# A change to a kernel

A Trainium2 kernel in raw Bass. Each change is traced through the code before it is run; then its result is given, and at the end why.

## The inputs

From the reference program:

~~~python
D_MODEL = 1024
BATCH = 1
SEQ = 1024
DEPTH = 1
DEC_BATCH = 8
DEC_SEQ = 8
PAST_LEN = 2048
PAGE_SIZE = 128
MIX_WIDTH = D_MODEL
DA_WIDTH = MIX_WIDTH // 2
DA_HEAD_DIM = 64
DA_HEADS = DA_WIDTH // (2 * DA_HEAD_DIM)
HG_WIDTH = MIX_WIDTH - DA_WIDTH
HG_EXPAND = 128
HG_HEADS = HG_WIDTH // HG_EXPAND
HG_DV = HG_WIDTH // HG_HEADS
HG_CHUNK = 64
Q_BLOCK = 128
N_GROUPS = 4
EXPERTS_PER_GROUP = 4
N_EXPERTS = N_GROUPS * EXPERTS_PER_GROUP
TOP_K_INNER = 2
EXPERT_FF = D_MODEL // 4
IN_COLS = 3 * DA_WIDTH + 4 * HG_WIDTH
EPS = 1e-6
NEG_INF = -1e30
kernel_name = "hymba_diffattn_hgrn2_hiermoe_step"
~~~

The reference program's inputs, by name, type and shape:

~~~text
x_prompt: float32 [1, 1024, 1024]
x_sample: float32 [8, 8, 1024]
cache_k: float32 [1, 160, 128, 4, 128]
cache_v: float32 [1, 160, 128, 4, 128]
state_hgrn: float32 [1, 8, 4, 128, 128]
page_table: int32 [8, 16]
norm1_w: float32 [1, 1024]
w_in: float32 [1, 1024, 3584]
q_norm_w: float32 [1, 64]
k_norm_w: float32 [1, 64]
lambda_q1: float32 [1, 64]
lambda_k1: float32 [1, 64]
lambda_q2: float32 [1, 64]
lambda_k2: float32 [1, 64]
subln_w: float32 [1, 128]
hg_lb: float32 [2, 512]
hg_norm_w: float32 [1, 128]
w_out: float32 [1, 1024, 1024]
norm2_w: float32 [1, 1024]
w_router_grp: float32 [1, 1024, 4]
b_router_grp: float32 [1, 4]
w_router_exp: float32 [1, 1024, 16]
b_router_exp: float32 [1, 16]
w_gate: float32 [1, 16, 1024, 256]
w_up: float32 [1, 16, 1024, 256]
w_down: float32 [1, 16, 256, 1024]
~~~

## The kernel

This version passes the check below. Parts that the changes do not touch are left out, as marked.

~~~python
from contextlib import ExitStack
import concourse.bass as bass
from concourse import mybir
F32 = mybir.dt.float32
I32 = mybir.dt.int32
U8 = mybir.dt.uint8
ALU = mybir.AluOpType
ACT = mybir.ActivationFunctionType
AX = mybir.AxisListType
D = 1024
KD = D // 128
SEQ = 1024
NT = SEQ // 128
DB, DS = 8, 8
NS = DB * DS
TOK = SEQ + NS
TILES = NT + 1
GROUPS = [(0, 384), (384, 384), (768, 320)]
HEADS = 4
PAGE = 128
PAGES = 16
PG = 4
NPG = PAGES // PG
NE, NG, EG = 16, 4, 4
# ... lines 25 to 37 left out
class Steps:
    def __init__(self, eng, sem):
        self.eng, self.sem, self.n, self.turn, self.per = eng, sem, 0, 0, 0
    def __call__(self, ins):
        ins.then_inc(self.sem, 1)
        self.n += 1
    def wait(self):
        self.eng.wait_ge(self.sem, self.turn * self.per + self.n)
    def begin(self, turn, per):
        self.turn, self.per, self.start = turn, per, self.n
# ... lines 48 to 58 left out
        sb = lambda n, s, dt=F32: ctx.enter_context(nc.sbuf_tensor(n, s, dt))
        m.ident = sb("ident", [128, 128])
# ... lines 61 to 80 left out
        m.ps = ctx.enter_context(nc.psum_tensor("ps", [128, 8, 512], F32))
# ... lines 82 to 99 left out
    sb = lambda n, s, dt=F32: ctx.enter_context(nc.sbuf_tensor(n, s, dt))
    made = []
    def sem(n):
        made.append(ctx.enter_context(nc.semaphore(n)))
        return made[-1]
    sem.made = made
# ... lines 106 to 111 left out
def norm_phase(nc, a, m):
    with ExitStack() as ctx:
        sb, sem = scope(nc, ctx)
# ... lines 115 to 150 left out
        def _(pool):
# ... lines 152 to 156 left out
            step.wait()
# ... lines 158 to 161 left out
            step.wait()
            step(pool.memset(m.halves[0:64, 0:64], 1.0 / 64))
            step.wait()
            step(pool.memset(m.halves[64:128, 64:128], 1.0 / 64))
            step.wait()
        POOL_ALL = 11
        @block.sync
        def _(sp):
# ... lines 170 to 185 left out
        def _(act):
            step = Steps(act, act_step)
            def scale_tile(t, u, n, turn):
                act.wait_ge(x_in[u], turn * 16 + 16)
                step(act.activation(junk[0:n, :], xb[0:n, u, :], ACT.Square, accum_out=ss[0:n, u:u + 1]))
                step.wait()
                step(act.activation(rs[0:n, u:u + 1], ss[0:n, u:u + 1], ACT.Ln, scale=1.0 / D, bias=m.eps[0:n, :]))
                step.wait()
                step(act.activation(rs[0:n, u:u + 1], rs[0:n, u:u + 1], ACT.Exp, scale=-0.5))
                step.wait()
                if not isinstance(t, int) or t >= 2:
                    act.wait_ge(transposed, (t - 1) * 2)
                act.activation(xs[0:n, u, :], xb[0:n, u, :], ACT.Copy, scale=rs[0:n, u:u + 1]).then_inc(xs_ready, 1)
# ... lines 199 to 212 left out
        def _(pe):
# ... lines 214 to 231 left out
        def _(dve):
# ... lines 233 to 240 left out
            step.wait()
# ... lines 242 to 244 left out
            step.wait()
            dve.sem_inc(small, 1)
# ... lines 247 to 260 left out
            step.wait()
            step(dve.tensor_scalar(m.coef[:, 1:2], prod[:, 0, 0:1], LAM_INIT, None, ALU.subtract))
            step(dve.reciprocal(hm[:, :], hs[:, :]))
            step.wait()
            step(dve.tensor_tensor(m.lb[:, :], hb[:, 0, :], hm[:, :], ALU.mult))
            step.wait()
            step(dve.tensor_scalar(m.lb1[:, :], m.lb[:, :], -1.0, 1.0, ALU.mult, ALU.add))
            step.wait()
def attention_phase(nc, a, out, m):
    w_in_d = a.w_in[0, :, :].rearrange("(k p) c -> p k c", p=128)
    with ExitStack() as ctx:
        sb, sem = scope(nc, ctx)
# ... lines 273 to 277 left out
        P = sb("a_P", [128, 2, SEQ])
        A = sb("a_A", [128, SEQ])
        AT = sb("a_AT", [128, SEQ])
# ... lines 281 to 294 left out
        kt_done, kt_ready = sem("a_kt_done"), sem("a_kt_ready")
        stored = sem("a_stored")
        saved = sem("a_saved")
        scored, max_ready, exp_done = sem("a_scored"), sem("a_max_ready"), sem("a_exp_done")
        a_ready, at_done, at_ready, av_done = sem("a_a_ready"), sem("a_at_done"), sem("a_at_ready"), sem("a_av_done")
# ... lines 300 to 306 left out
        def _(sp):
# ... lines 308 to 311 left out
            sp.sem_inc(stored, 1)
            with sp.Fori(0, HEADS) as h:
                for n, w in enumerate((wq, wk, wv)):
                    sp.wait_ge(projected[n] if n < 2 else v8_done, h + 1)
                    sp.dma_start(w[:, :, :], w_in_d[:, :, bass.ds(h * 128 + n * 512, 128)]).then_inc(w_in[n], 16)
# ... lines 317 to 319 left out
                sp.wait_ge(kt_ready, h + 1)
# ... lines 321 to 324 left out
        def _(pool):
            for s in old_sems:
                pool.sem_clear(s)
            pool.sem_inc(saved, 1)
# ... lines 329 to 339 left out
        def _(pe):
# ... lines 341 to 356 left out
            for s in (*projected, v8_done, at_done):
                pe.sem_inc(s, 1)
            with pe.Fori(0, HEADS) as h:
# ... lines 360 to 378 left out
                last.then_inc(kt_done, 1)
                pe.wait_ge(kt_ready, h + 1)
                def score(i):
                    L = (i + 1) * 128
                    for mm in range(2):
                        if i:
                            pe.wait_ge(exp_done, h * 16 + 2 * i - 1 + mm)
                        for c in range(0, L, 512):
                            w0 = min(512, L - c)
                            last = pe.matmul(m.ps[:, 2 * mm + c // 512, 0:w0],
                                             qT[64 * mm:64 * mm + 64, i * 128:i * 128 + 128],
                                             kT[64 * mm:64 * mm + 64, c:c + w0], start=True, stop=True)
                        last.then_inc(scored, 1)
                score(0)
                for i in range(NT):
# ... lines 394 to 396 left out
                    if i:
                        pe.wait_ge(at_ready, h * NT + i)
# ... lines 399 to 401 left out
                    last.then_inc(at_done, 1)
                    pe.wait_ge(at_ready, h * NT + i + 1)
# ... lines 404 to 406 left out
                    last.then_inc(av_done, 1)
# ... lines 408 to 412 left out
        def _(act):
            step = Steps(act, act_step)
            act.sem_inc(o_read, 1)
            load_ln_exp(nc, act)
            with act.Fori(0, HEADS) as h:
                step.begin(h, 2)
                for n, (z, s, banks) in enumerate(((zq, sq, (0, 1, 2)), (zk, sk, (3, 4, 5)))):
                    act.wait_ge(projected[n], h + 1 + 1)
                    for (c0, w0), b in zip(GROUPS, banks):
                        act.activation(z[:, c0:c0 + w0], m.ps[:, b, 0:w0], ACT.Copy)
                        last = act.activation(s[:, c0:c0 + w0], m.ps[:, b, 0:w0], ACT.Square)
                    last.then_inc(squared[n], 1)
                for n, (rr, banks) in enumerate(((rq, (0, 1, 2)), (rk, (3, 4, 5)))):
# ... lines 426 to 431 left out
                def exps(i):
                    L = (i + 1) * 128
                    for mm in range(2):
                        act.wait_ge(max_ready, h * 16 + 2 * i + mm + 1)
                        act.activation(P[:, mm, 0:L], flat[:, 1024 * mm:1024 * mm + L], ACT.Exp,
                                       bias=nmx[:, mm:mm + 1], accum_out=l[:, mm:mm + 1]).then_inc(exp_done, 1)
                exps(0)
                for i in range(NT):
                    act.wait_ge(at_done, h * NT + i + 1 + 1)
                    L = (i + 1) * 128
                    act.activation(AT[:, 0:L], flat[:, 2048:2048 + L], ACT.Copy).then_inc(at_ready, 1)
                    if i + 1 < NT:
                        exps(i + 1)
                act.wait_ge(av_done, h * NT + NT)
                act.wait_ge(head_done, h + 1)
                for g in range(2):
                    step(act.activation(oT[:, g * 512:g * 512 + 512], m.ps[:, 6 + g, :], ACT.Copy))
# ... lines 449 to 458 left out
        def _(dve):
            step = Steps(dve, dve_step)
            dve.sem_inc(head_done, 1)
            with dve.Fori(0, HEADS) as h:
                step.begin(h, 44)
# ... lines 464 to 474 left out
                dve.wait_ge(kt_done, h + 1)
                for g in range(2):
                    step(dve.tensor_copy(kt[:, 4 * g:4 * g + 4, :], m.ps[:, 3 + g, :].rearrange("p (t e) -> p t e", t=4)))
                dve.tensor_copy(kt[0:NS, NT, :], m.ps[0:NS, 5, 0:128]).then_inc(kt_ready, 1)
                def maxes(i):
                    L = (i + 1) * 128
                    for mm in range(2):
                        dve.wait_ge(scored, h * 16 + 2 * i + mm + 1)
                        d = flat[:, 1024 * mm + L - 128:1024 * mm + L]
                        step(dve.tensor_tensor(d, d, m.causal[:, :], ALU.add))
                        step.wait()
# ... lines 486 to 488 left out
                for i in range(NT):
                    L = (i + 1) * 128
                    dve.wait_ge(exp_done, h * 16 + 2 * i + 2)
                    step(dve.reciprocal(r[:, :], l[:, :]))
                    step.wait()
                    step(dve.tensor_tensor(r[:, :], r[:, :], m.coef[:, :], ALU.mult))
                    step.wait()
                    dve.wait_ge(at_done, h * NT + i + 1)
                    step(dve.tensor_scalar(A[:, 0:L], P[:, 0, 0:L], r[:, 0:1], None, ALU.mult))
                    step.wait()
                    dve.scalar_tensor_tensor(A[:, 0:L], P[:, 1, 0:L], r[:, 1:2], A[:, 0:L],
# ... lines 500 to 506 left out
def hgrn_phase(nc, a, out, m):
# ... lines 508 to 512 left out
    with ExitStack() as ctx:
        sb, sem = scope(nc, ctx)
# ... lines 515 to 521 left out
        bmask = sb("h_bmask", [NS, DB])
# ... lines 523 to 525 left out
        E = sb("h_E", [128, 2, TOK])
        X = sb("h_X", [128, 2, TOK])
        AT = sb("h_AT", [128, TILES, 128])
        v = sb("h_v", [128, TILES, 128])
        ket = sb("h_ket", [128, TILES, 128])
        eB = sb("h_eB", [128, NT + DB])
        S = sb("h_S", [128, NT + 1, 128])
        Ss = sb("h_Ss", [128, DB, 128])
        Sn = sb("h_Sn", [128, DB, 128])
        vblk = sb("h_vblk", [NS, DB, 128])
# ... lines 536 to 542 left out
        sub_done, exp_done, x_ready, level_done, level_read = (sem(f"h_{n}") for n in (
            "sub_done", "exp_done", "x_ready", "level_done", "level_read"))
# ... lines 545 to 550 left out
        gate, gate_pool = sem("h_gate"), sem("h_gate_pool")
# ... lines 552 to 563 left out
        def _(sp):
            state = a.state_hgrn[0, :, :, :, :].rearrange("b h k v -> h k b v")
            new = out.hgrn_sample[0, :, :, :, :].rearrange("b h k v -> h k b v")
            sp.sem_inc(stored, 1)
            with sp.Fori(0, HEADS) as h:
                for n in ORDER:
                    sp.wait_ge(v8_done if n == "v" else projected[n], h + 1)
                    sp.dma_start(w[n][:, :, :], w_in_d[:, :, bass.ds(h * 128 + FIRST[n], 128)]).then_inc(w_in[n], 16)
# ... lines 572 to 578 left out
        def _(pool):
# ... lines 580 to 587 left out
            pool.memset(keep[:, SEQ:TOK].rearrange("p (n c) -> p n c", c=DS)[:, :, 0:1], 0.0).then_inc(iota_done, 1)
            with pool.Fori(0, HEADS) as h:
                pool.wait_ge(o_done, h + 1)
                pool.sem_inc(gate_pool, 1)
                pool.memset(AT[:, :, :], 0.0).then_inc(at_zero, 1)
# ... lines 593 to 597 left out
                for lv in range(LEVELS):
                    u = lv % 2
                    pool.wait_ge(exp_done, h * LEVELS + lv + 1)
                    if lv >= 2:
                        pool.wait_ge(level_done, h * NL + lv - 1)
                    ke, _, _ = halves(kk, lv)
                    _, qo, _ = halves(q, lv)
                    ee, eo, _ = halves(E[:, u, :], lv)
                    xe, xo, _ = halves(X[:, u, :], lv)
# ... lines 607 to 609 left out
        def _(pe):
# ... lines 611 to 621 left out
            for s in (*projected.values(), v8_done, o_done):
                pe.sem_inc(s, 1)
            with pe.Fori(0, HEADS) as h:
# ... lines 625 to 640 left out
                for t in range(TILES):
                    last = pe.transpose(flat[0:rows(t), (3072 + t * 128 if t < NT else 2560):(3200 + t * 128 if t < NT else 2688)],
                                        kd[:, cols(t)], m.ident[:, :])
# ... lines 644 to 672 left out
                for t in range(NT):
                    o = flat[:, t * 128:t * 128 + 128]
                    pe.matmul(o, S[:, t, :], qe[:, cols(t)], start=True, stop=False)
                    pe.matmul(o, v[:, t, :], AT[:, t, :], start=False, stop=True)
                for n in range(DB):
                    pe.matmul(m.ps[:, 2, n * DS:n * DS + DS], Ss[:, n, :], qe[:, SEQ + n * DS:SEQ + n * DS + DS],
                              start=(n == 0), stop=False, skip_group_check=True)
                last = pe.matmul(m.ps[:, 2, 0:NS], v[0:NS, NT, :], AT[0:NS, NT, 0:NS], start=False, stop=True,
# ... lines 681 to 687 left out
        def _(act):
            OG = ((0, 0, 512), (1, 512, 512), (2, 1024, NS))
            act.sem_inc(o_read, 1)
            with act.Fori(0, HEADS) as h:
# ... lines 692 to 704 left out
                bs = b[:, SEQ:TOK].rearrange("p (n c) -> p n c", c=DS)[:, :, DS - 1:DS]
                act.activation(eB[:, 0:NT].unsqueeze(2), bp, ACT.Exp)
                act.activation(eB[:, NT:NT + DB].unsqueeze(2), bs, ACT.Exp)
# ... lines 708 to 710 left out
                for lv in range(LEVELS):
                    wd = TOK if lv < SAMPLE_LEVELS else SEQ
                    act.wait_ge(sub_done, h * LEVELS + lv + 1)
                    act.activation(E[:, lv % 2, 0:wd], E[:, lv % 2, 0:wd], ACT.Exp).then_inc(exp_done, 1)
                act.wait_ge(o_done, h + 1 + 1)
                act.wait_ge(head_done, h + 1)
                for bk, s0, n0 in OG:
                    act.activation(oT[:, s0:s0 + n0], m.ps[:, bk, 0:n0], ACT.Copy)
# ... lines 719 to 721 left out
                for bk, (_, s0, n0) in zip((3, 6, 7), OG):
# ... lines 723 to 727 left out
        def _(dve):
# ... lines 729 to 733 left out
            setup.wait()
            setup(dve.tensor_scalar(sh[:, :], si[:, :], 3, None, ALU.logical_shift_right))
            setup.wait()
            setup(dve.tensor_tensor(bmask[:, :], sh[0:NS, 0:DB], ti[0:NS, 0:DB], ALU.is_equal))
            setup.wait()
            for lv in range(LEVELS):
                setup(dve.tensor_scalar(sh[:, :], xi[:, :], lv, None, ALU.logical_shift_right))
                setup.wait()
                setup(dve.scalar_tensor_tensor(mask[:, lv, :], sh[:, :], 1, gt[:, :], ALU.is_equal, ALU.mult))
                setup.wait()
            step = Steps(dve, dve_step)
            dve.sem_inc(head_done, 1)
            dve.sem_inc(mixed, 1)
            with dve.Fori(0, HEADS) as h:
                step.begin(h, 19)
                dve.wait_ge(sig["f"], h + 1)
                step(dve.tensor_scalar(f[:, :], f[:, :], m.lb1[:, bass.ds(h, 1)], m.lb[:, bass.ds(h, 1)], ALU.mult, ALU.add))
                step.wait()
                dve.sem_inc(f_ready, 1)
# ... lines 753 to 756 left out
                for c0, c1, c in ((0, SEQ, 128), (SEQ, TOK, DS)):
# ... lines 758 to 761 left out
                def subs(lv):
# ... lines 763 to 765 left out
                    ee, eo, _ = halves(E[:, lv % 2, :], lv)
                    dve.tensor_tensor(ee, br, be, ALU.subtract)
                    dve.tensor_tensor(eo, bo, br, ALU.subtract).then_inc(sub_done, 1)
                def collect(lv):
                    dve.wait_ge(level_done, h * NL + lv + 1)
                    if lv:
                        dve.wait_ge(level_read, h * NL + lv)
                    dve.sem_inc(gate, 1)
                    u = lv % 2
                    mk = mask[:, lv, :].unsqueeze(1).to_broadcast([128, 4, 128])
                    for g2 in range(2):
                        last = dve.copy_predicated(AT[:, 4 * g2:4 * g2 + 4, :], mk,
                                                   m.ps[:, 2 * u + g2, :].rearrange("p (t n) -> p t n", t=4))
                    if lv in SL:
                        last = dve.copy_predicated(AT[0:NS, NT, 0:NS], mask[0:NS, lv, 0:NS], m.ps[0:NS, 4 + u, 0:NS])
                    last.then_inc(level_read, 1)
# ... lines 782 to 797 left out
                step.wait()
                dve.tensor_tensor(vblk[:, :, :], v[0:NS, NT, :].unsqueeze(1).to_broadcast([NS, DB, 128]),
                                  bmask[:, :].unsqueeze(2).to_broadcast([NS, DB, 128]), ALU.mult).then_inc(v8_ready, 1)
# ... lines 801 to 805 left out
                collect(0)
# ... lines 807 to 810 left out
                for t in range(NT):
                    ins = dve.scalar_tensor_tensor(S[:, t + 1, :], S[:, t, :], eB[:, t:t + 1],
                                                   flat[:, 3072 + t * 128:3200 + t * 128], ALU.mult, ALU.add)
                    step(ins)
                    step.wait()
                dve.sem_inc(s_ready, 1)
                for lv in range(1, NL):
                    collect(lv)
# ... lines 819 to 822 left out
                for n in range(DB):
                    step(dve.scalar_tensor_tensor(Sn[:, n, :], Ss[:, n, :], eB[:, NT + n:NT + n + 1],
                                                  flat[:, 2048 + n * 128:2176 + n * 128], ALU.mult, ALU.add))
                step.wait()
                dve.sem_inc(s_ready, 1)
                dve.wait_ge(ro_ready, h + 1)
                dve.scalar_tensor_tensor(oT[:, :], oT[:, :], m.hgw[:, :], ro[:, :], ALU.mult, ALU.mult).then_inc(head_done, 1)
                dve.wait_ge(head_done, h + 1 + 1)
                dve.tensor_tensor(m.mixT[:, bass.ds(h + HEADS, 1), :].squeeze(1), oT[:, :], g[:, :], ALU.mult).then_inc(mixed, 1)
                step.end(HEADS)
def decode_phase(nc, a, out, m):
    KEYS = PAGES * PAGE
    with ExitStack() as ctx:
        sb, sem = scope(nc, ctx)
        pt = sb("d_pt", [1, DB * PAGES], I32)
        K = sb("d_K", [128, 2, PG, 512])
        V = sb("d_V", [128, 2, PAGES, 512])
        Vn = sb("d_Vn", [DS, 2, 512])
        sN = sb("d_sN", [128, DS])
        KT = sb("d_KT", [128, 2, HEADS, PG * PAGE])
# ... lines 843 to 850 stand in the diff
        C = sb("d_C", [128, 2, 32])
        cmask = sb("d_cmask", [128, DS])
        pr = sb("d_pr", [128, 1], I32)
        tq = sb("d_tq", [128, 1], I32)
        tk = sb("d_tk", [128, DS], I32)
        tqf = sb("d_tqf", [128, 1])
        mx = sb("d_mx", [128, 2])
        nmx = sb("d_nmx", [128, 1])
        l = sb("d_l", [128, 2])
        r = sb("d_r", [128, 1])
        oS = sb("d_oS", [128, HEADS, NS])
        so = sb("d_so", [128, HEADS, NS])
        ro = sb("d_ro", [128, HEADS, NS])
        gate = sem("d_gate")
# ... lines 865 to 877 stand in the diff
        block = ctx.enter_context(nc.Block())
# ... lines 879 to 885 stand in the diff
            with eng.Fori(0, DB // 2 - 1) as i:
                unit(i * 2 + 1, 1, i)
                unit(i * 2 + 2, 0, i)
            unit(DB - 1, 1, DB // 2 - 1)
        @block.sync
        def _(sp):
            sp.dma_start(pt[:, :], a.page_table.rearrange("(o b) n -> o (b n)", o=1)).then_inc(pt_in, 16)
            sp.wait_ge(pt_in, 16)
            def load(b, u, early):
                for g in range(NPG):
                    s = g % 2
                    _, pages = nc.values_load_multi_w_load_instructions(
                        pt[0:1, bass.ds(b * PAGES + g * PG, PG)], engines=[mybir.EngineType.SP], min_val=0,
# ... lines 899 to 905 stand in the diff
                            sp.sem_inc(gate, 1)
                        sp.dma_start(K[:, s, j, :], kc[page, :, :]).then_inc(k_in[s], 16)
                        sp.dma_start(V[:, u, g * PG + j, :], vc[page, :, :]).then_inc(v_in[u], 16)
                sp.dma_start(Vn[:, u, :], out.v_sample[0, b, :, :, :].rearrange("t h e -> t (h e)")).then_inc(v_in[u], 16)
            load(0, 0, True)
            load(1, 1, True)
            with sp.Fori(1, DB // 2) as i:
                for u in range(2):
                    load(i * 2 + u, u, False)
        @block.gpsimd
        def _(pool):
            pool.memset(pat0[:, :], 0.0).then_inc(iota_done, 1)
            pool.memset(pat1[:, :], 0.0).then_inc(iota_done, 1)
            pool.iota(pr[:, :], [[0, 1]], base=0, channel_multiplier=1).then_inc(iota_done, 1)
            pool.iota(tk[:, :], [[1, DS]], base=0, channel_multiplier=0).then_inc(iota_done, 1)
            pool.wait_ge(iota_done, 4)
            for p, base in ((pat0, 0), (pat1, -DS)):
                v = p[:, :].rearrange("p (h t) -> p h t", h=HEADS)
                pool.affine_select(out=v, in_=v, compare_op=ALU.not_equal, fill=1.0, base=base,
# ... lines 925 to 997 stand in the diff
            mean = m.ps[:, 0, 0:HEADS * NS].rearrange("p (h t) -> p h t", h=HEADS)
            act.activation(ro[:, :, :], mean, ACT.Ln, bias=m.eps[:, :]).then_inc(o_read, 1)
            act.wait_ge(o_read, 1)
            act.activation(ro[:, :, :], ro[:, :, :], ACT.Exp, scale=-0.5).then_inc(ro_ready, 1)
        @block.vector
        def _(dve):
            setup = Steps(dve, setup_step)
            dve.wait_ge(iota_done, 6)
            setup(dve.tensor_scalar(tq[:, :], pr[:, :], DS - 1, None, ALU.bitwise_and))
            setup(dve.scalar_tensor_tensor(pat[:, :], pat1[:, :], m.coef[:, 1:2], pat0[:, :], ALU.mult, ALU.add))
            setup.wait()
            setup(dve.tensor_copy(tqf[:, :], tq[:, :]))
            setup.wait()
# ... lines 1011 to 1058 stand in the diff
def mix_phase(nc, a, m):
    NR = NG + NE
    with ExitStack() as ctx:
        sb, sem = scope(nc, ctx)
        wo = sb("m_wo", [128, KD, D])
        wr = sb("m_wr", [128, KD, NR])
        br = sb("m_br", [128, NR])
        xb = sb("m_xb", [128, 2, D])
        hs = sb("m_hs", [128, 2, D])
        ss = sb("m_ss", [128, 2])
        LG = sb("m_LG", [128, TILES, NR])
        place = sb("m_place", [128, TILES, EG])
        gm, gz, tm, v1, v2, w1, w2 = (sb(f"m_{n}", [128, TILES]) for n in ("gm", "gz", "tm", "v1", "v2", "w1", "w2"))
        t4, ohg, oh1, oh2, es, ge = (sb(f"m_{n}", [128, TILES, EG]) for n in ("t4", "ohg", "oh1", "oh2", "es", "ge"))
# ... lines 1073 to 1075 left out
        before = sb("m_before", [128, 128])
# ... lines 1077 to 1094 left out
        shifted, exp_done, v_diff, exp2_done = (sem(f"m_{n}") for n in ("shifted", "exp_done", "v_diff", "exp2_done"))
# ... lines 1096 to 1104 left out
        def _(sp):
# ... lines 1106 to 1131 left out
        def _(pool):
            step = Steps(pool, pool_step)
            def do(ins):
                step(ins)
                step.wait()
            do(pool.memset(LG[:, :, :], 0.0))
            for e in range(EG):
                do(pool.memset(place[:, :, e:e + 1], float(EG - e)))
# ... lines 1140 to 1152 left out
            for p in (m.pos1, m.pos2):
                for t in range(TILES):
                    n = rows(t)
                    pool.indirect_dma_start(m.slot_rows, bass.IndirectOffsetOnAxis(ap=p[0:n, t:t + 1], axis=0),
# ... lines 1157 to 1160 left out
        def _(pe):
            def project(t):
                u, n = t % 2, rows(t)
                for b in range(2):
# ... lines 1165 to 1168 left out
                    for k in range(KD):
                        ins = pe.matmul(m.ps[0:n, 2 * u + b, :], m.mixT[:, k, cols(t)], wo[:, k, b * 512:b * 512 + 512],
                                        start=(k == 0), stop=(k == KD - 1))
                    ins.then_inc(mixed, 1)
            def route(t):
                u, n = t % 2, rows(t)
                pe.wait_ge(hs_ready, t + 1)
                for b in range(2):
                    if t >= 1:
                        pe.wait_ge(evacuated, 2 * (t - 1) + b + 1)
                    for c in range(4):
                        k = 4 * b + c
                        ins = pe.transpose(m.ps[:, 4 + b, c * 128:c * 128 + n], hs[0:n, u, k * 128:k * 128 + 128],
                                           m.ident[0:n, 0:n])
                    ins.then_inc(transposed, 1)
# ... lines 1184 to 1188 left out
                for k in range(KD):
                    ins = pe.matmul(m.ps[0:n, 6 + u, 0:NR], m.xT[:, k, cols(t)], wr[:, k, :],
                                    start=(k == 0), stop=(k == KD - 1))
                ins.then_inc(routed, 1)
# ... lines 1193 to 1197 left out
            def turn_rows():
                pe.wait_ge(rows_in, 16)
                pe.transpose(m.ps[:, 2, 0:SLOTS], rows_t[:, :], m.ident[0:SLOTS, 0:SLOTS]).then_inc(rows_done, 1)
# ... lines 1201 to 1208 left out
        def _(act):
            load_ln_exp(nc, act)
            step = Steps(act, act_step)
            for t in range(TILES):
# ... lines 1213 to 1218 left out
                step.wait()
                step(act.activation(ss[0:n, u:u + 1], ss[0:n, u:u + 1], ACT.Ln, scale=1.0 / D, bias=m.eps[0:n, :]))
                step.wait()
                step(act.activation(ss[0:n, u:u + 1], ss[0:n, u:u + 1], ACT.Exp, scale=-0.5))
                step.wait()
                act.activation(hs[0:n, u, :], m.Y[0:n, t, :], ACT.Copy, scale=ss[0:n, u:u + 1]).then_inc(hs_ready, 1)
            act.wait_ge(shifted, 1)
            act.activation(t4[:, :, :], t4[:, :, :], ACT.Exp).then_inc(exp_done, 1)
# ... lines 1227 to 1229 left out
        def _(dve):
# ... lines 1231 to 1255 left out
            def do(ins):
                step(ins)
                step.wait()
            def first_max(oh, x, mx):
                do(dve.tensor_reduce(mx[:, :], x, AX.X, ALU.max))
                do(dve.tensor_tensor(oh[:, :, :], x, wide(mx), ALU.is_equal))
                do(dve.tensor_tensor(oh[:, :, :], oh[:, :, :], place[:, :, :], ALU.mult))
                do(dve.tensor_reduce(tm[:, :], oh[:, :, :], AX.X, ALU.max))
                do(dve.tensor_tensor(oh[:, :, :], place[:, :, :], wide(tm), ALU.is_equal))
# ... lines 1265 to 1267 left out
            dve.sem_inc(shifted, 1)
            dve.wait_ge(exp_done, 1)
# ... lines 1270 to 1278 left out
            dve.sem_inc(v_diff, 1)
# ... lines 1280 to 1290 left out
            dve.sem_inc(sel_ready, 1)
# ... lines 1292 to 1304 left out
            for n, (s, p) in enumerate(((sel1, m.pos1), (sel2, m.pos2))):
# ... lines 1306 to 1308 left out
            dve.sem_inc(pos_ready, 1)
# ... lines 1310 to 1320 left out
def moe_phase(nc, a, out, m):
    FC = FF // 128
    EW = KD * 2 * FF
    with ExitStack() as ctx:
        sb, sem = scope(nc, ctx)
# ... lines 1326 to 1354 left out
        def _(sp):
# ... lines 1356 to 1359 left out
            def landed(r, turn):
                sp.wait_ge(w_in[r], turn * 48 + 48)
                sp.sem_inc(w_ready, 1)
            def replace(e, r, turn):
                tiles = sp.value_load(m.cum[0:1, bass.ds(e - RING, 1)], min_val=0, max_val=SLOTS)
# ... lines 1365 to 1377 left out
        def _(pool):
            def gather(i, u, turn):
                if turn is not None:
                    pool.wait_ge(x_in[u], turn * 16)
                    pool.wait_ge(x_turned, i - 1)
                pool.tensor_copy(idx[:, u:u + 1], m.slot_tok[:, bass.ds(i, 1)]).then_inc(idx_ready, 1)
                pool.wait_ge(idx_ready, i + 1)
                pool.sem_inc(pool_gate, 1)
                pool.indirect_dma_start(xg[:, u, :], None, m.hn_rows,
                                        bass.IndirectOffsetOnAxis(ap=idx[:, u:u + 1], axis=0)).then_inc(x_in[u], 16)
# ... lines 1388 to 1394 left out
            for t in range(TILES):
# ... lines 1396 to 1398 left out
                for j, p in enumerate((m.pos1, m.pos2)):
                    pool.indirect_dma_start(back[0:n, s, j, :], None, m.expert_rows,
                                            bass.IndirectOffsetOnAxis(ap=p[0:n, t:t + 1], axis=0)).then_inc(back_in[s], 16)
        @block.tensor
        def _(pe):
            def turn_x(i, u, turn):
                pe.wait_ge(x_in[u], turn * 16 + 16)
                if not (isinstance(i, int) and i == 0):
                    pe.wait_ge(xt_ready, i)
                for k in range(KD):
                    ins = pe.transpose(m.ps[:, k // 4, k % 4 * 128:k % 4 * 128 + 128],
                                       xg[:, u, k * 128:k * 128 + 128], m.ident[:, :])
                ins.then_inc(x_turned, 1)
            def expert_of(i):
                e = pe.value_load(m.tile_expert[0:1, bass.ds(i, 1)], min_val=0, max_val=NE - 1)
                r = pe.value_load(m.tile_ring[0:1, bass.ds(i, 1)], min_val=0, max_val=RING - 1)
                return e, r
            def up(i, u):
# ... lines 1417 to 1419 left out
                for k in range(KD):
                    ins = pe.matmul(m.ps[:, 2 + u, :], xgT[:, u, k, :], up_k[:, bass.ds(r * KD + k, 1), :].squeeze(1),
                                    start=(k == 0), stop=(k == KD - 1))
                ins.then_inc(up_done, 1)
            def down(i, u):
                r = pe.value_load(m.tile_ring[0:1, bass.ds(i, 1)], min_val=0, max_val=RING - 1)
                pe.wait_ge(hid_ready, i + 1)
                for f in range(FC):
                    ins = pe.transpose(m.ps[:, 4 + u, f * 128:f * 128 + 128], hid[:, u, f * 128:f * 128 + 128], m.ident[:, :])
                ins.then_inc(h_turned, 1)
                pe.wait_ge(ht_ready, i + 1)
                if not (isinstance(i, int) and i == 0):
                    pe.wait_ge(o_left, i)
                    pe.wait_ge(o_right, i)
                for b in range(2):
                    for f in range(FC):
                        ins = pe.matmul(m.ps[:, 6 + b, :], hT[:, u, f * 128:f * 128 + 128],
                                        down_w[:, bass.ds(r * FC + f, 1), b * 512:b * 512 + 512].squeeze(1),
                                        start=(f == 0), stop=(f == FC - 1))
                    ins.then_inc(tile_done if b else down_done, 1)
            pe.sem_inc(tile_done, 1)
# ... lines 1441 to 1460 left out
        def _(act):
# ... lines 1462 to 1464 left out
            def rest(i, u, turn):
                act.wait_ge(h_turned, i + 1)
                act.activation(hT[:, u, :], m.ps[:, 4 + u, 0:FF], ACT.Copy).then_inc(ht_ready, 1)
                act.wait_ge(down_done, i + 1)
                if not (isinstance(turn, int) and turn == 0):
                    act.wait_ge(o_stored[u], turn * 16)
                act.activation(oE[:, u, 0:512], m.ps[:, 6, :], ACT.Copy).then_inc(o_left, 1)
                act.wait_ge(o_left, i + 1)
                act.wait_ge(o_right, i + 1)
                act.sem_inc(act_gate, 1)
# ... lines 1475 to 1494 left out
        def _(dve):
            def turn(i, u):
                for b in range(2):
# ... lines 1498 to 1501 left out
                    ins = dve.tensor_tensor(xgT[:, u, 4 * b:4 * b + 4, :], p, wn, ALU.mult)
                ins.then_inc(xt_ready, 1)
# ... lines 1504 to 1560 left out
    for name, shape in _OUTS:
# ... lines 1562 to 1565 left out
~~~

## The check

Each version is built for the chip and then run in the instruction-level simulator with its race detector on. The run must end, and the outputs must be finite and agree with the reference within bounds. A version can fail by a data race, a semaphore race, a deadlock, NaN or inf, wrong values, a read of memory that it has not written, or a refusal by the build. The simulator fills memory that was never written with NaN and refuses most reads of bytes that still belong to an earlier tile.

## Change 1, to the kernel above

~~~diff
--- before.py
+++ after.py
@@ -843,8 +843,9 @@
         qb = sb("d_qb", [128, 2, HEADS, 32])
         kb = sb("d_kb", [128, 2, HEADS, DS])
         P = sb("d_P", [128, 2, KEYS + DS])
-        AT = sb("d_AT", [128, PAGES * 32])
-        ATn = sb("d_ATn", [DS, 32])
+        PT = sb("d_PT", [128, 2, PG * 128])
+        PTn = sb("d_PTn", [DS, 128])
+        O = sb("d_O", [128, 512])
         pat0 = sb("d_pat0", [128, 32])
         pat1 = sb("d_pat1", [128, 32])
         pat = sb("d_pat", [128, 32])
@@ -865,13 +866,12 @@
         pt_in = sem("d_pt_in")
         k_in = [sem("d_k_in0"), sem("d_k_in1")]
         v_in = [sem("d_v_in0"), sem("d_v_in1")]
-        k_used = sem("d_k_used")
         kt_done = sem("d_kt_done")
         kt_ready = [sem("d_kt_ready_even"), sem("d_kt_ready_odd")]
         qb_ready, scored, max_ready, exp_done, c_ready = (sem(f"d_{n}") for n in (
             "qb_ready", "scored", "max_ready", "exp_done", "c_ready"))
-        at_done, at_ready, at_done_lag, av_done, o_ready = (sem(f"d_{n}") for n in (
-            "at_done", "at_ready", "at_done_lag", "av_done", "o_ready"))
+        pt_done, pt_ready, new_done, new_read = (sem(f"d_{n}") for n in ("pt_done", "pt_ready", "new_done", "new_read"))
+        av_done, acc_ready, picked, o_ready = (sem(f"d_{n}") for n in ("av_done", "acc_ready", "picked", "o_ready"))
         o_squared, o_meaned, o_read, ro_ready = (sem(f"d_{n}") for n in ("o_squared", "o_meaned", "o_read", "ro_ready"))
         iota_done, setup_step, dve_step, act_step = (sem(f"d_{n}") for n in (
             "iota_done", "setup_step", "dve_step", "act_step"))
@@ -879,7 +879,7 @@
         flat = m.ps[:, :, :].rearrange("p b n -> p (b n)")
         kc = a.cache_k[0, :, :, :, :].rearrange("n p h e -> n p (h e)")
         vc = a.cache_v[0, :, :, :, :].rearrange("n p h e -> n p (h e)")
-        S_NEW, AT_NEW, OT = m.ps[:, 6, 0:DS], m.ps[0:DS, 4, 0:32], m.ps[:, 5, 0:32]
+        S_NEW, PT_NEW, OT = m.ps[:, 4, 0:DS], m.ps[0:DS, 4, 128:256], m.ps[:, 7, 0:HEADS * DS]
         VROUND = (PAGES + 1) * 16
         def requests(eng, unit):
             unit(0, 0, None)
@@ -899,7 +899,7 @@
                         max_val=a.cache_k.shape[1] - 1)
                     for j, page in enumerate(pages):
                         if j == 0 and (not early or b * NPG + g >= 2):
-                            sp.wait_ge(k_used, b * NPG + g - 1)
+                            sp.wait_ge(kt_done, (b * NPG + g - 1) * HEADS)
                             sp.sem_inc(gate, 1)
                         if j == 0 and g == 0 and not early:
                             sp.wait_ge(av_done, b - 1)
@@ -925,73 +925,122 @@
                                    pattern=[[-32, HEADS], [-1, DS]], channel_multiplier=1).then_inc(iota_done, 1)
         @block.tensor
         def _(pe):
-            def scores(b, u, first):
-                for g in range(NPG):
+            def transpose_keys(b, g, h, first):
+                if h == 0:
                     pe.wait_ge(k_in[g % 2], (b * 2 + g // 2 + 1) * PG * 16)
+                if not (first and g == 0 and h < 2):
+                    pe.wait_ge(kt_ready[h % 2], b * 8 + g * 2 + h // 2)
+                if not first and g == 0 and h == 0:
+                    pe.wait_ge(new_read, b)
+                for j in range(PG):
+                    ins = pe.transpose(m.ps[:, 4 + h % 2, j * 128:j * 128 + 128],
+                                       K[:, g % 2, j, h * 128:h * 128 + 128], m.ident[:, :])
+                ins.then_inc(kt_done, 1)
+            def score(b, u, g, h):
+                pe.wait_ge(kt_ready[h % 2], b * 8 + g * 2 + h // 2 + 1)
+                return pe.matmul(m.ps[32 * h:32 * h + 32, g, :], qb[:, u, h, :], KT[:, g % 2, h, :],
+                                 start=True, stop=True)
+            def transpose_map(b, u, g):
+                if g:
+                    pe.wait_ge(pt_ready, b * NPG + g)
+                else:
+                    pe.wait_ge(exp_done, b + 1)
+                    pe.wait_ge(o_ready, b + 1)
+                for j in range(PG):
+                    p = (g * PG + j) * 128
+                    ins = pe.transpose(m.ps[:, 7, j * 128:j * 128 + 128], P[:, u, p:p + 128], m.ident[:, :])
+                ins.then_inc(pt_done, 1)
+            def values(b, u, g):
+                pe.wait_ge(pt_ready, b * NPG + g + 1)
+                for j in range(PG):
+                    pe.matmul(m.ps[:, 6, :], PT[:, g % 2, j * 128:j * 128 + 128], V[:, u, g * PG + j, :],
+                              start=(g == 0 and j == 0), stop=False)
+            def new_values(b, u):
+                pe.wait_ge(new_read, b + 2)
+                pe.matmul(m.ps[:, 6, :], PTn[:, :], Vn[:, u, :], start=False, stop=True).then_inc(av_done, 1)
+            def pick(b, u):
+                pe.wait_ge(acc_ready, b + 1)
+                pe.wait_ge(c_ready, b + 1)
+                for h in range(HEADS):
+                    ins = pe.matmul(m.ps[:, 7, h * DS:h * DS + DS], O[:, h * 128:h * 128 + 128],
+                                    C[:, u, h * DS:h * DS + DS], start=True, stop=True)
+                ins.then_inc(picked, 1)
+            def unit(b, u, i):
+                last = isinstance(b, int) and b == DB - 1
+                pe.wait_ge(qb_ready, b + 1)
+                if i is not None:
+                    pe.wait_ge(exp_done, b)
+                for g in range(1, NPG):
                     for h in range(HEADS):
-                        if not (first and g == 0 and h < 2):
-                            pe.wait_ge(kt_ready[h % 2], b * 8 + g * 2 + h // 2)
-                        if g == 0 and h == 1 and not first:
-                            pe.wait_ge(o_ready, b)
-                        for j in range(PG):
-                            ins = pe.transpose(m.ps[:, 4 + h % 2, j * 128:j * 128 + 128],
-                                               K[:, g % 2, j, h * 128:h * 128 + 128], m.ident[:, :])
-                        ins.then_inc(kt_done, 1)
-                    if g == 0:
-                        pe.wait_ge(qb_ready, b + 1)
-                        if not first:
-                            pe.wait_ge(exp_done, b)
-                    for p in range(2):
-                        pe.wait_ge(kt_ready[p], b * 8 + g * 2 + 2)
-                    for h in range(HEADS):
-                        ins = pe.matmul(m.ps[32 * h:32 * h + 32, g, :], qb[:, u, h, :], KT[:, g % 2, h, :],
-                                        start=True, stop=True)
-                    ins.then_inc(k_used, 1)
+                        transpose_keys(b, g, h, i is None)
+                        score(b, u, g - 1, h)
+                    if i is not None:
+                        if g == 1:
+                            pe.wait_ge(v_in[1 - u], i * VROUND + VROUND)
+                        else:
+                            values(b - 1, 1 - u, g - 2)
+                        transpose_map(b - 1, 1 - u, g - 1)
                 for h in range(HEADS):
-                    ins = pe.matmul(m.ps[32 * h:32 * h + 32, 6, 0:DS], qb[:, u, h, :],
+                    score(b, u, NPG - 1, h)
+                for h in range(HEADS):
+                    ins = pe.matmul(m.ps[32 * h:32 * h + 32, 4, 0:DS], qb[:, u, h, :],
                                     kb[:, u, h, :], start=True, stop=True)
                 ins.then_inc(scored, 1)
-            def values(b, u, i):
-                pe.wait_ge(c_ready, b + 1)
-                pe.wait_ge(at_ready, b + 1)
-                for j in range(PAGES):
-                    pe.matmul(m.ps[:, 7, j * 32:j * 32 + 32], P[:, u, j * 128:j * 128 + 128], C[:, u, :],
-                              start=True, stop=True)
-                pe.matmul(AT_NEW, P[:, u, KEYS:KEYS + DS], C[:, u, :], start=True, stop=True).then_inc(at_done, 1)
-                pe.wait_ge(v_in[u], i * VROUND + VROUND)
-                pe.wait_ge(at_ready, b + 2)
-                for h in range(HEADS):
-                    o = m.ps[:, 5, h * DS:h * DS + DS]
-                    for j in range(PAGES):
-                        pe.matmul(o, V[:, u, j, h * 128:h * 128 + 128],
-                                  AT[:, j * 32 + h * DS:j * 32 + h * DS + DS], start=(j == 0), stop=False)
-                    ins = pe.matmul(o, Vn[:, u, h * 128:h * 128 + 128], ATn[:, h * DS:h * DS + DS],
-                                    start=False, stop=True)
-                ins.then_inc(av_done, 1)
-            def unit(b, u, i):
-                scores(b, u, i is None)
                 if i is not None:
-                    values(b - 1, 1 - u, i)
+                    pe.transpose(PT_NEW, P[:, 1 - u, KEYS:KEYS + DS], m.ident[:, :]).then_inc(new_done, 1)
+                    values(b - 1, 1 - u, 2)
+                    transpose_map(b - 1, 1 - u, 3)
+                if not last:
+                    for h in range(2):
+                        transpose_keys(b + 1, 0, h, False)
+                if i is not None:
+                    values(b - 1, 1 - u, 3)
+                    new_values(b - 1, 1 - u)
+                if not last:
+                    for h in range(2, HEADS):
+                        transpose_keys(b + 1, 0, h, False)
+                if i is not None:
+                    pick(b - 1, 1 - u)
+            for h in range(HEADS):
+                transpose_keys(0, 0, h, True)
             requests(pe, unit)
-            values(DB - 1, 1, DB // 2 - 1)
+            pe.wait_ge(v_in[1], DB // 2 * VROUND)
+            pe.wait_ge(new_read, DB)
+            pe.wait_ge(exp_done, DB)
+            pe.transpose(PT_NEW, P[:, 1, KEYS:KEYS + DS], m.ident[:, :]).then_inc(new_done, 1)
+            for g in range(NPG):
+                transpose_map(DB - 1, 1, g)
+                values(DB - 1, 1, g)
+            new_values(DB - 1, 1)
+            pick(DB - 1, 1)
             pe.wait_ge(o_squared, 1)
             pe.matmul(m.ps[:, 0, 0:HEADS * NS], m.ones[:, :], so[:, :, :].rearrange("p h t -> p (h t)"),
                       start=True, stop=True).then_inc(o_meaned, 1)
         @block.scalar
         def _(act):
             load_ln_exp(nc, act)
+            def keys(b, g):
+                for h in (1, 3):
+                    act.wait_ge(kt_done, b * 16 + g * 4 + h + 1)
+                    act.activation(KT[:, g % 2, h, :], m.ps[:, 5, :], ACT.Copy).then_inc(kt_ready[1], 1)
+            def map_out(b, g):
+                act.wait_ge(pt_done, b * NPG + g + 1)
+                act.activation(PT[:, g % 2, :], m.ps[:, 7, :], ACT.Copy).then_inc(pt_ready, 1)
             def unit(b, u, i):
-                for g in range(NPG):
-                    for h in (1, 3):
-                        act.wait_ge(kt_done, b * 16 + g * 4 + h + 1)
-                        act.activation(KT[:, g % 2, h, :], m.ps[:, 5, :], ACT.Copy).then_inc(kt_ready[1], 1)
+                for g in range(1, NPG):
+                    keys(b, g)
+                    if i is not None and g >= 2:
+                        map_out(b - 1, g - 1)
                 act.wait_ge(max_ready, b + 1)
-                if i is not None:
-                    act.wait_ge(at_done_lag, b)
                 act.activation(P[:, u, 0:KEYS], flat[:, 0:KEYS], ACT.Exp, bias=nmx[:, :], accum_out=l[:, 0:1])
                 act.activation(P[:, u, KEYS:KEYS + DS], sN[:, :], ACT.Exp, bias=nmx[:, :],
                                accum_out=l[:, 1:2]).then_inc(exp_done, 1)
+                if not (isinstance(b, int) and b == DB - 1):
+                    keys(b + 1, 0)
+            keys(0, 0)
             requests(act, unit)
+            for g in (1, 2):
+                map_out(DB - 1, g)
             act.wait_ge(o_ready, DB + 1)
             act.activation(so[:, :, :], oS[:, :, :], ACT.Square).then_inc(o_squared, 1)
             act.wait_ge(o_meaned, 1)
@@ -1011,48 +1060,73 @@
             setup(dve.tensor_scalar(cmask[:, :], tk[:, :], tqf[:, :], NEG, ALU.is_gt, ALU.mult))
             setup.wait()
             dve.sem_inc(o_ready, 1)
-            dve.sem_inc(at_ready, 1)
-            dve.sem_inc(at_done_lag, 1)
             step = Steps(dve, dve_step)
-            def unit(b, u, i):
-                if not isinstance(b, int) or b >= 2:
-                    dve.wait_ge(scored, b - 1)
+            def keys(b, g):
+                for h in (0, 2):
+                    dve.wait_ge(kt_done, b * 16 + g * 4 + h + 1)
+                    dve.tensor_copy(KT[:, g % 2, h, :], m.ps[:, 4, :]).then_inc(kt_ready[0], 1)
+            def queries(b, u):
                 dve.tensor_copy(kb[:, u, :, :], m.kS[:, :, bass.ds(b * DS, DS)])
                 dve.tensor_copy(qb[:, u, :, :], m.qbd[:, :, bass.ds(b, 1), :].squeeze(2)).then_inc(qb_ready, 1)
-                for g in range(NPG):
-                    for h in (0, 2):
-                        dve.wait_ge(kt_done, b * 16 + g * 4 + h + 1)
-                        dve.tensor_copy(KT[:, g % 2, h, :], m.ps[:, 4, :]).then_inc(kt_ready[0], 1)
+            def map_out(b, g):
+                dve.wait_ge(pt_done, b * NPG + g + 1)
+                dve.tensor_copy(PT[:, g % 2, :], m.ps[:, 7, :]).then_inc(pt_ready, 1)
+            def new_map(b):
+                dve.wait_ge(new_done, b + 1)
+                dve.tensor_copy(PTn[:, :], PT_NEW).then_inc(new_read, 1)
+            def collect(b):
+                dve.wait_ge(av_done, b + 1)
+                dve.tensor_copy(O[:, :], m.ps[:, 6, :]).then_inc(acc_ready, 1)
+            def unit(b, u, i):
+                last = isinstance(b, int) and b == DB - 1
+                for g in range(1, NPG):
+                    keys(b, g)
+                    if i is not None and g == 1:
+                        map_out(b - 1, 0)
                 dve.wait_ge(scored, b + 1)
+                if i is not None:
+                    dve.wait_ge(new_done, b)
                 step(dve.tensor_tensor(sN[:, :], S_NEW, cmask[:, :], ALU.add))
+                if i is not None:
+                    new_map(b - 1)
+                step.wait()
+                if i is None:
+                    dve.sem_inc(new_read, 1)
                 step(dve.tensor_reduce(mx[:, 0:1], flat[:, 0:KEYS], AX.X, ALU.max))
-                step.wait()
                 step(dve.tensor_reduce(mx[:, 1:2], sN[:, :], AX.X, ALU.max))
                 step.wait()
                 dve.tensor_reduce(nmx[:, :], mx[:, :], AX.X, ALU.max, negate=True).then_inc(max_ready, 1)
                 if i is not None:
-                    collect(b - 1)
+                    map_out(b - 1, 3)
+                if not last:
+                    queries(b + 1, 1 - u)
+                    keys(b + 1, 0)
                 dve.wait_ge(exp_done, b + 1)
                 step(dve.tensor_tensor(r[:, :], l[:, 0:1], l[:, 1:2], ALU.add))
                 step.wait()
                 step(dve.reciprocal(r[:, :], r[:, :]))
                 step.wait()
                 dve.tensor_scalar(C[:, u, :], pat[:, :], r[:, :], None, ALU.mult).then_inc(c_ready, 1)
-            def collect(b):
-                dve.wait_ge(at_done, b + 1)
-                step(dve.tensor_copy(AT[:, :], m.ps[:, 7, :]))
-                dve.tensor_copy(ATn[:, :], AT_NEW).then_inc(at_ready, 1)
-                dve.sem_inc(at_done_lag, 1)
-                dve.wait_ge(av_done, b + 1)
+                if i is not None:
+                    collect(b - 1)
+                    place(b - 1)
+            def place(b):
+                dve.wait_ge(picked, b + 1)
                 dve.tensor_copy(oS[:, :, bass.ds(b * DS, DS)], OT.rearrange("p (h t) -> p h t", h=HEADS)).then_inc(o_ready, 1)
+            queries(0, 0)
+            keys(0, 0)
             unit(0, 0, None)
             with dve.Fori(0, DB // 2 - 1) as i:
-                step.begin(i, 12)
+                step.begin(i, 10)
                 unit(i * 2 + 1, 1, i)
                 unit(i * 2 + 2, 0, i)
                 step.end(DB // 2 - 1)
             unit(DB - 1, 1, DB // 2 - 1)
+            new_map(DB - 1)
+            map_out(DB - 1, 0)
+            map_out(DB - 1, 3)
             collect(DB - 1)
+            place(DB - 1)
             dve.wait_ge(ro_ready, 1)
             dve.scalar_tensor_tensor(m.mixT[:, 0:HEADS, SEQ:TOK], oS[:, :, :], m.subw[:, :], ro[:, :, :],
                                      ALU.mult, ALU.mult)
~~~

### Trace

1. The diff, in order.
- SBUF: `AT`, `ATn` go. `PT` [128, 2, 512], `PTn` [8, 128] and `O` [128, 512] come, about 4.4 KiB net per partition.
- Semaphores: `k_used`, `at_done`, `at_ready`, `at_done_lag` go. `pt_done`, `pt_ready`, `new_done`, `new_read`, `acc_ready`, `picked` come.
- PSUM: `S_NEW` moves to bank 4, `PT_NEW` is bank 4 columns 128:256, `OT` is bank 7, and bank 6 accumulates P times V.
- SP: the K slot guard becomes `kt_done`; the `av_done` guard stays.
- PE: P is transposed and multiplied by V, then reduced by C. Key transposes run one group ahead, so those of unit b+1's group 0 are issued in unit b.
- ACT: `keys`, `map_out` for maps 1 and 2.
- DVE: `queries`, `keys`, `map_out`, `new_map`, `collect`, `place`; the turn is 10 steps.

2. Layout and legality. `PT_NEW` is the transpose of P[:, 8 columns], 8x128, and `PTn` receives it. `new_values` multiplies lhsT [8,128] by Vn [8,512] into 512 fp32 of bank 6, one whole bank. `pick` uses O[:, 128 columns] as lhsT and C[:, 8 columns], giving [128, 8] in bank 7. The sum over partitions of O times C is the old P·C·V product in another order. All copies out of PSUM are on DVE or ACT. `PTn`, `PT` and `O` are each written before their reads, by `new_read`, `pt_ready` and `acc_ready`.

3. Step counting. Does `step.begin(i, 10)` match? Each unit steps sN, two reduces, add, reciprocal: 5. Two units make 10, so the constant fits.

4. Bank 4 sharing. Can PE write `PT_NEW` while DVE reads `S_NEW`? In unit b DVE has `dve.wait_ge(new_done, b)`, and unit 1's transpose brings `new_done` to 1, so DVE reads only after that write. The next key transpose into bank 4 is held by `pe.wait_ge(new_read, b)` with its own b. For keys of unit 2 that is 2: unit 0's `sem_inc` gives 1 and `new_map(0)` in unit 1 gives 2. It closes, since `new_map` follows the `S_NEW` read on DVE, whose queue the Trainium skill's PSUM page calls strict FIFO.

5. Bank 7 and `pt_ready`, b-1=0. Map 0 waits for `o_ready` 1 (the setup increment) and `exp_done` 1. DVE copies it, so `pt_ready` is 1. PE then issues map 1, ACT copies to 2, PE issues map 2, ACT copies to 3, PE issues map 3, DVE copies to 4. Each increment is gated by a `pt_done` that PE gives only after seeing the previous `pt_ready`, so the two incrementing engines are ordered.

6. KT slots. Key copies for group g+1 go to the slot `score(g-1)` used. Each copy is gated by `kt_done` of transpose (g+1, h), issued after `score(g-1, h)`. The Trainium skill's TensorE page says matmuls complete in program order, so the old operand has been read.

7. K slot refill. For group G=b*4+g, `sp.wait_ge(kt_done, (G-1)*4)` demands that group G-2 be transposed. For G=2 the value is 4, which is group 0's four increments. That count is right.

8. Now `load(2, 0, False)`, the first trip of SP's loop. At g=0, j=0 SP waits for `kt_done` >= (8-1)*4 = 28, that is groups 0 to 6. PE reaches that in unit 1 at g=2. Next comes `if j == 0 and g == 0 and not early:` with `sp.wait_ge(av_done, b - 1)`, here `av_done` >= 1. Only after that is `sp.dma_start(K[:, s, j, :], ...)` for group 8 issued. Does PE give `av_done` 1 without needing group 8's keys?

9. PE, run by hand. Before the units: keys of group 0. `unit(0, 0, None)`: groups 1, 2, 3, then scores of group 3 and S_NEW, then `transpose_keys(1, 0, h)` for all four h. Group 4 comes from the early `load(1, 1, True)`, whose guard for G=4 is `kt_done` >= 12, met by groups 0 to 2. No `values` run, so `av_done` is 0 at the end of unit 0.

10. PE `unit(1, 1, 0)`: groups 5, 6, 7 with maps 0 to 2; their K loads have guards 16, 20 and 24, all met as groups 3, 4 and 5 are transposed. The V wait is `v_in[0]` >= 272, which the early load of batch 0 supplies. Then scores of group 3, S_NEW, `PT_NEW`, `values(0, 0, 2)`, map 3. Next in program order is:

`if not last:` / `transpose_keys(b + 1, 0, h, False)` for h 0 and 1.

With b+1=2, g=0, h=0 its first wait is `pe.wait_ge(k_in[g % 2], (b * 2 + g // 2 + 1) * PG * 16)`: `k_in[0]` >= (4+0+1)*64 = 320.

11. What can have reached `k_in[0]`? Slot 0 takes groups 0, 2, 4, 6: four loads of 64, so 256. The fifth is group 8, which SP issues only after `av_done` >= 1.

12. Who raises `av_done`? Only `new_values`, with `.then_inc(av_done, 1)`. For batch 0 it is called in unit 1 by `new_values(b - 1, 1 - u)`, after `values(b - 1, 1 - u, 3)`, and both stand after the two `transpose_keys(2, 0, ...)` calls. PE cannot pass its wait at 320 to reach it. SP stands at `av_done` 1 with group 8's K unissued. That is a cycle of two queues.

13. Could another line break it? The `early` flag is False for b=2, so the `av_done` wait is taken; SP has no other queue carrying K, and the K and V loads share this one loop body. The old code called `scores(b)` then `values(b-1)` within a unit, and `scores(2)` came a whole unit after `values(0)`, so its same guard could be met. The lookahead for keys now moves the need for batch 2's K ahead of the release of batch 0's V.

14. Remaining places. C[:, u, :] is overwritten two units later, after `place` saw `picked`. qb and kb of slot 1-u are rewritten after `scored` b+1. At the tail, the order `new_map`, `map_out(7,0)`, `map_out(7,3)` follows PE's order. The SBUF total cannot be formed from the printed lines.

15. Weighing: the slots and banks traced before the stall are ordered, and no race appeared on the path through unit 1. The cycle between SP at `av_done` >= 1 and PE at `k_in[0]` >= 320 holds on every schedule, independent of data. The forecast is a hang in unit 1 of the decode phase.

Verdict before the run: it deadlocks (chance of passing: 3 in 100).

### Result

The version deadlocked.

~~~text
DeadlockException: Deadlock detected!
simulate(): machine quiescent with 7 timeline(s) still parked — deadlock:
  Core 0: PE waits for SP, SP waits for PE.
  The program has branches, so an instruction said to be still to come may never run.
  Core 0: PE is stuck at I-3652 (RegisterAlu, just before kernel.py:936): d_k_in0 (Sem198) is 256 and must be >= 320. SP I-2747 (DMACopy, kernel.py:907) would add 16, but comes 2 instructions after I-2742, where SP is stuck; 15 more instructions would add to it.
  Core 0: SP is stuck at I-2742 (EventSemaphore, just before kernel.py:907): d_av_done (Sem214) is 0 and must be >= 1. PE I-3672 (Matmult, kernel.py:960) would add 1, but comes 15 instructions after I-3652, where PE is stuck; 3 more instructions would add to it.
  Core 0: PL is stuck at I-4598 (EventSemaphore, just before kernel.py:1211): barrier_Pool_Activation_PE_DVE_SP_gather (Sem96) is 0 and must be >= 4. ACT I-4589 (Drain, just before kernel.py:108) would add 1, but comes 44 instructions after I-4199, where ACT is stuck; 11 more instructions would add to it.
  Core 0: ACT is stuck at I-4199 (Activation, kernel.py:1025): d_kt_done (Sem202) is 32 and must be >= 34. PE I-3478 (Matmult, kernel.py:936) adds 1 on each pass of its loop, and PE is stuck in that loop at I-3652; 43 more instructions would add to it.
  Core 0: DVE is stuck at I-4415 (TensorCopy, kernel.py:1067): d_kt_done (Sem202) is 32 and must be >= 33. PE I-3478 (Matmult, kernel.py:936) adds 1 on each pass of its loop, and PE is stuck in that loop at I-3652; 43 more instructions would add to it.
~~~

## Trying a fix

Steps 10 to 12 found it: PE needs `d_k_in0` at 320 and has 256, while SP needs `d_av_done` at 1 and has 0. Only V's slot needs `av_done`; all four K pages of group 0 must be issued before that wait.

~~~diff
--- before.py
+++ after.py
@@ -902,8 +902,9 @@
                             sp.wait_ge(kt_done, (b * NPG + g - 1) * HEADS)
                             sp.sem_inc(gate, 1)
-                        if j == 0 and g == 0 and not early:
-                            sp.wait_ge(av_done, b - 1)
-                            sp.sem_inc(gate, 1)
                         sp.dma_start(K[:, s, j, :], kc[page, :, :]).then_inc(k_in[s], 16)
+                    if g == 0 and not early:
+                        sp.wait_ge(av_done, b - 1)
+                        sp.sem_inc(gate, 1)
+                    for j, page in enumerate(pages):
                         sp.dma_start(V[:, u, g * PG + j, :], vc[page, :, :]).then_inc(v_in[u], 16)
                 sp.dma_start(Vn[:, u, :], out.v_sample[0, b, :, :, :].rearrange("t h e -> t (h e)")).then_inc(v_in[u], 16)
~~~

Group 8's four K loads need only `kt_done` 28, so `k_in[0]` reaches 320 and PE goes on to raise `av_done`. Group 9 is needed only in unit 2. V and `Vn` still follow the guard, and both counts per round are unchanged. The four page registers live longer, across both loops. A race or wrong value hidden behind the stall is the larger risk, though the handshakes of later units and the tail also close by hand. Chance of passing: 86 in 100.

The patched version passed the check.

The pass confirms that the cycle is gone, and that the decode units and tail behind the stall hold under the check; the patched version was not run on a chip. The patch cures the fault: V and `Vn` keep their guard. It gives up the page-by-page alternation of K and V in every group, the early loads included. K of groups 1 to 3 still stands behind `av_done`, harmlessly, and no other printed place needs mending.

## Why change 1 failed

A wait can be met only if its increment does not stand behind an instruction that itself waits for what the guard holds back. In-order queues make that a matter of the code, not of timing. The same guard stood in the passing kernel, where `values(0)` closed unit 1 before `scores(2)` asked for K.

A chip run (not run) would hang too: the wait is unsatisfiable by the code, and the Trainium skill's "Debugging Trainium Hangs" names that as a usual cause.

The trace in hindsight. The forecast was right. Steps 8 to 12 decided it, and their numbers recount. Step 13 has one false detail: "`scores(2)` came a whole unit after `values(0)`". In the old order `values(0)` closes unit 1 and `scores(2)` opens unit 2, so it follows directly; the conclusion stands. No step rested on left-out lines for the finding. The failing run stopped in unit 1 and left the PSUM and slot orders of later units unexercised; the patched version ran through them and passed.

To carry over. When a change makes one queue consume a load earlier (lookahead), check every wait in front of that load on the issuing queue, and confirm that no increment it needs stands behind the new early wait, on the consumer's own queue or through another queue. A guard meant for one buffer, such as V, that also holds back another, such as K, is one place to look.
